# A change to a kernel

A Trainium2 kernel in Tile for eight cores. Each change is traced through the code before it is run; then its result is given, and at the end why.

## The inputs

From the reference program:

~~~python
D_MODEL = 1024
BATCH = 1
SEQ = 256
DEPTH = 2
N_MIXERS = 2
N_NSA_LAYERS = (DEPTH + 1) // 2
N_HG_LAYERS = DEPTH // 2
EPS = 1e-6
ROPE_THETA = 10000.0
NSA_HEADS = 16
NSA_KV_GROUPS = 4
NSA_HPG = NSA_HEADS // NSA_KV_GROUPS
NSA_HEAD_DIM = D_MODEL // NSA_HEADS
NSA_Q_W = NSA_HEADS * NSA_HEAD_DIM
NSA_KV_W = NSA_KV_GROUPS * NSA_HEAD_DIM
NSA_IN = 2 * NSA_Q_W + 6 * NSA_KV_W + 3 * NSA_HEADS
CMP_BLOCK = 32
CMP_STRIDE = 16
CMP_HIDDEN = 4 * NSA_HEAD_DIM
SEL_BLOCK = 64
SEL_TOPK = 16
WINDOW = 512
NSA_QBLOCK = 128
HG_EXPAND = 128
HG_HEADS = D_MODEL // HG_EXPAND
HG_KDIM = HG_EXPAND
HG_VDIM = D_MODEL // HG_HEADS
HG_K_W = HG_HEADS * HG_KDIM
HG_V_W = HG_HEADS * HG_VDIM
HG_IN = 2 * HG_K_W + 2 * HG_V_W
HG_CHUNK = 64
kernel_name = "nsa_hgrn2_interleaved_hybrid"
_drawn_inputs = setup_float32
def setup_float32(seed: int = 0) -> dict:
    key = jax.random.key(0)
    ks = jax.random.split(key, 16)
    nrm = lambda k, shape: jax.random.normal(k, shape, jnp.float32)
    w = lambda k, shape, fan_in: nrm(k, shape) * fan_in ** -0.5
    hd = NSA_HEAD_DIM
    return {
        "x": nrm(ks[0], (BATCH, SEQ, D_MODEL)),
        "norm_w": 1.0 + 0.01 * nrm(ks[1], (DEPTH, D_MODEL)),
        "nsa_w_in": w(ks[2], (N_NSA_LAYERS, D_MODEL, NSA_IN), D_MODEL),
        "nsa_pe_k": 0.02 * nrm(ks[3], (N_NSA_LAYERS, CMP_BLOCK, hd)),
        "nsa_pe_v": 0.02 * nrm(ks[4], (N_NSA_LAYERS, CMP_BLOCK, hd)),
        "nsa_wk1": w(ks[5], (N_NSA_LAYERS, CMP_BLOCK * hd, CMP_HIDDEN), CMP_BLOCK * hd),
        "nsa_wk2": w(ks[6], (N_NSA_LAYERS, CMP_HIDDEN, hd), CMP_HIDDEN),
        "nsa_wv1": w(ks[7], (N_NSA_LAYERS, CMP_BLOCK * hd, CMP_HIDDEN), CMP_BLOCK * hd),
        "nsa_wv2": w(ks[8], (N_NSA_LAYERS, CMP_HIDDEN, hd), CMP_HIDDEN),
        "nsa_w_out": w(ks[9], (N_NSA_LAYERS, NSA_Q_W, D_MODEL), NSA_Q_W),
        "hg_w_in": w(ks[10], (N_HG_LAYERS, D_MODEL, HG_IN), D_MODEL),
        "hg_lb_logits": 0.5 * nrm(ks[11], (DEPTH, HG_K_W)),
        "hg_norm": 1.0 + 0.01 * nrm(ks[12], (N_HG_LAYERS, HG_V_W)),
        "hg_w_out": w(ks[13], (N_HG_LAYERS, HG_V_W, D_MODEL), HG_V_W),
        "final_norm": 1.0 + 0.01 * nrm(ks[14], (D_MODEL,)),
    }
def setup_float32(seed=0):
    import zlib
    import numpy as np
    out = dict(_drawn_inputs(seed))
    spreads = {}
    factors = {'norm_w': 6.819,
     'nsa_pe_k': 8.0,
     'nsa_pe_v': 32.893,
     'hg_norm': 60.462,
     'final_norm': 33.144}
    for name, (base, spread) in spreads.items():
        noise = np.random.default_rng([zlib.crc32(name.encode()), seed]).standard_normal(out[name].shape)
        drawn = base * np.exp(spread * noise) if base else spread * noise
        out[name] = __import__('jax').numpy.asarray(drawn.astype(out[name].dtype))
    for name, factor in factors.items():
        out[name] = (out[name] * factor).astype(out[name].dtype)
    return out
def setup_inputs():
    return {k: jnp.asarray(v).astype(jnp.bfloat16) for k, v in setup_float32(0).items()}
~~~

## The kernel

This version passes the check below. Parts that the changes do not touch are left out, as marked.

~~~python
import numpy as np
import ml_dtypes
import concourse.bass as bass
from concourse import mybir
from concourse.masks import make_identity
from concourse.replica_groups import PhysicalAddress, get_dma_mask_from_physical, logical_to_physical_core_id
AF = mybir.ActivationFunctionType
ALU = mybir.AluOpType
AX = mybir.AxisListType
BF = mybir.dt.bfloat16
F32 = mybir.dt.float32
ET = mybir.EngineType
G8 = [list(range(8))]
NEG = -1.0e30
def input_shard_spec():
    return {}
def _consts():
    p = np.arange(128)
    c = {}
    ident = np.eye(128)
    causal = np.where(p[None, :] <= p[:, None], 0.0, NEG)
    pat = (p[:, None] % 32 == p[None, :] % 32) * 1.0
# ... lines 23 to 39 left out
    cc = np.tile(np.cos(angc), (4, 1)) * 0.125**0.5
    sc = np.concatenate([-np.sin(angc), np.sin(angc)] * 2, 0) * 0.125**0.5
    c["F"] = np.concatenate([rt.reshape(128, -1), cc, sc, (p[:, None] // 32 == np.arange(4)[None, :]) * 1.0], 1).astype(np.float32)
    sel = np.zeros((8, 128, 2, 32))
    for j in range(8):
        for par in range(2):
            for b in range(16):
                tok = 16 * b + 2 * j + par
                sel[j, tok % 128, tok // 128, par * 16 + b] = 1.0
    c["S"] = sel.reshape(1024, 64).astype(ml_dtypes.bfloat16)
    sumsel = (p[:, None] % 16 == n[None, :]).astype(np.float32)
    vm = np.zeros((128, 2))
    for r in range(32):
        vm[r, r // 16] = 1.0
    M = np.zeros((2, 128, 8, 128))
    D = np.zeros((2, 128, 8, 128))
    for tau in range(2):
        for li in range(8):
            m = 128 >> li
            for a in range(128):
                g = 128 * tau + a
                blk = (g // (2 * m)) * 2 * m
                refi = blk + m - 1
                s = 128 * tau + p
                if g <= refi:
                    M[tau, :, li, a] = (s > g) & (s <= refi)
                    D[tau, a, li, a] = 1.0
                else:
                    M[tau, :, li, a] = (s > refi) & (s <= g)
    assert np.array_equal(M[0, :, 1:], M[1, :, 1:]) and np.array_equal(D[0, :, 1:], D[1, :, 1:])
    fm = np.zeros((128, 5, 32))
    for i, m in enumerate((8, 4, 2, 1)):
        s = p[:, None] % 32
        q = np.arange(32)[None, :]
        fm[:, i] = (s // (2 * m) == q // (2 * m)) & ((s // m) % 2 == 0) & ((q // m) % 2 == 1)
    fm[:, 4] = p[:, None] % 32 == np.arange(32)[None, :]
    bm = np.zeros((128, 4, 32))
    for j in range(4):
        bm[32 * j : 32 * j + 32, j] = 1.0
    c["H"] = np.concatenate([M[0].reshape(128, 1024), M[1][:, 0], fm.reshape(128, 160), bm.reshape(128, 128)], 1).astype(
        ml_dtypes.bfloat16
    )
    assert np.array_equal(D[0], ident[:, None, :] * (1 - M[0]))
    c["B"] = np.concatenate([sumsel, vm], 1).astype(ml_dtypes.bfloat16)
    return c
def kernel(tc, ins, outs):
    with tc.manual_schedule(engines={ET.PE, ET.SP, ET.Activation, ET.DVE}):
        _body(tc, ins, outs)
def _body(tc, ins, outs):
    nc = tc.nc
    C = _consts()
    dA = nc.inline_tensor(C["A"], name="cst_a")
    dF = nc.inline_tensor(C["F"], name="cst_f")
    dS = nc.inline_tensor(C["S"], name="cst_s")
    dH = nc.inline_tensor(C["H"], name="cst_h")
    dB = nc.inline_tensor(C["B"], name="cst_b")
    NF = C["F"].shape[1]
    NH = C["H"].shape[1]
    x = ins["x"]
    W = ins["nsa_w_in"]
    WH = ins["hg_w_in"]
    out = outs[0]
    sy = nc.sync
    act = nc.scalar
    dve = nc.vector
    pool = nc.gpsimd
    pe = nc.tensor
    pid = nc.sync.partition_id()
    grp = pid // 2
    with tc.sbuf_pool(name="sb", bufs=1) as sb, tc.tile_pool(name="ps", bufs=1, space=bass.MemoryType.PSUM) as ps:
        def T(name, shape, dt=BF):
            return sb.tile(list(shape), dt, name=name, tag=name)
        def P(bank, name, shape, dt=F32):
            return ps.tile(list(shape), dt, name=name, tag="bank" + bank)
        xn = T("xn", [128, 2, 1024])
        act.dma_start(out=xn[:, 0, :], in_=x[0, 0:128, :])
        cA = T("cA", [128, 448])
        vec = T("vec", [16, 128])
        act.dma_start(out=vec[:], in_=ins["norm_w"][:, :].rearrange("l (k p) -> (l k) p", p=128))
        ident = T("ident", [128, 128])
        make_identity(nc, ident[:])
        ident = ident[:]
        causal = cA[:, 128:256]
        act.dma_start(out=xn[:, 1, :], in_=x[0, 128:256, :])
        act.preload_act_table_set("natural_log_exp_and_others")
        Wk = W[0].rearrange("(k p) c -> p k c", p=128)
        wqk = T("wqk", [128, 8, 4, 64])
        selt = T("selt", [128, 2, 32])
        for kh in range(2):
            ks_ = slice(4 * kh, 4 * kh + 4)
            sy.dma_start(
                out=wqk[:, ks_, 0:2, :].rearrange("p k a c -> p k (a c)"), in_=Wk[:, ks_, bass.ds(pid * 128, 128)]
            )
            for b in range(2):
                sy.dma_start(out=wqk[:, ks_, 2 + b, :], in_=Wk[:, ks_, bass.ds(grp * 64 + 1536 + 512 * b, 64)])
            if kh == 0:
                sy.dma_start(out=selt[:].rearrange("p a b -> p (a b)"), in_=dS[bass.ds(pid * 128, 128), :])
        cF = T("cF", [128, NF], F32)
        rope = cF[:, 0:256].rearrange("p (t a d) -> p t a d", t=2, a=2)
        csc = cF[:, 256:288].rearrange("p (i n) -> p i n", i=2)
        rmask = cF[:, 288:292]
        wkc = T("wkc", [128, 8, 512])
        sy.dma_start(out=wkc[:, 0:4, :], in_=Wk[:, 0:4, 1024:1536])
        sy.dma_start(out=cF[:], in_=dF[:, :])
        sy.dma_start(out=wkc[:, 4:8, :], in_=Wk[:, 4:8, 1024:1536])
        pev = T("pev", [4, 128])
        for i, nm_ in enumerate(("nsa_pe_k", "nsa_pe_v")):
            sy.dma_start(
                out=pev[2 * i : 2 * i + 2, :],
                in_=ins[nm_][0].rearrange("c d -> (c d)").rearrange("(a r) -> a r", a=2)[:, bass.ds(pid * 128, 128)],
            )
        sy.dma_start(out=cA[:, 128:448], in_=dA[:, 128:448])
        cB = T("cB", [128, 18])
        sy.dma_start(out=cB[:], in_=dB[:, :])
        sumsel = cB[:, 0:16]
        w1 = T("w1", [128, 2, 2, 256])
        for kv, nm_ in enumerate(("nsa_wk1", "nsa_wv1")):
            sy.dma_start(
                out=w1[:, kv, :, :],
                in_=ins[nm_][0].rearrange("(a r) f -> r a f", a=2)[bass.ds(pid * 128, 128), :, :],
            )
        wvz = T("wvz", [128, 8, 262])
        sy.dma_start(out=wvz[:, :, 134:262], in_=Wk[:, :, bass.ds(pid * 128 + 2608, 128)])
        sy.dma_start(out=wvz[:, :, 128:134], in_=Wk[:, :, bass.ds(pid * 6 + 2560, 6)])
        w2 = T("w2", [128, 2, 2, 64])
        for kv, nm_ in enumerate(("nsa_wk2", "nsa_wv2")):
            sy.dma_start(out=w2[:, kv, :, :], in_=ins[nm_][0].rearrange("(a p) f -> p a f", p=128))
        for b in range(2):
            sy.dma_start(out=wvz[:, :, 64 * b : 64 * b + 64], in_=Wk[:, :, bass.ds(grp * 64 + 1792 + 512 * b, 64)])
        wo = T("wo", [128, 8, 1024])
        wov = ins["nsa_w_out"][0].rearrange("(k p) c -> p k c", p=128)
        def load_wo(k):
            return sy.dma_start(out=wo[:, k : k + 2, :], in_=wov[:, k : k + 2, :])
        xs = T("xs", [128, 256])
        for j in range(4):
            sy.dma_start(out=xs[32 * j : 32 * j + 32, :], in_=x[0, bass.ds(pid * 32, 32), 256 * j : 256 * j + 256])
        gated1 = load_wo(0)
        load_wo(2)
        lbl = T("lbl", [128, 2, 128])
        gnb = T("gnb", [128, 128])
        fnb = T("fnb", [128, 256])
        for l in range(2):
            sy.dma_start(out=lbl[:, l, :], in_=ins["hg_lb_logits"][l : l + 1, bass.ds(pid * 128, 128)].to_broadcast([128, 128]))
        lbc = T("lbc", [128, 2])
        for l in range(2):
            sy.dma_start(out=lbc[:, l : l + 1], in_=ins["hg_lb_logits"][l, bass.ds(pid * 128, 128)].unsqueeze(1))
        load_wo(4)
        load_wo(6)
        whg = T("whg", [128, 4, 8, 128])
        WHv = WH[0].rearrange("(k p) c -> p k c", p=128)
        def load_whg(i, off, k0=0, k1=8):
            return sy.dma_start(out=whg[:, i, k0:k1, :], in_=WHv[:, k0:k1, bass.ds(pid * 128 + off, 128)])
        cH = T("cH", [128, NH])
        Mx = cH[:, 0:1024].rearrange("p (l a) -> p l a", l=8)
        M1 = cH[:, 1024:1152]
        fmask = cH[:, 1152:1312].rearrange("p (l a) -> p l a", l=5)
        bmask = cH[:, 1312:1440].rearrange("p (j a) -> p j a", j=4)
        load_whg(0, 1024)
        gated2 = load_whg(1, 0)
        load_whg(3, 2048, 0, 4)
        gated3 = load_whg(3, 2048, 4, 8)
        sy.dma_start(out=cH[:], in_=dH[:, :])
        load_whg(2, 3072)
        sy.dma_start(out=gnb[:], in_=ins["hg_norm"][0:1, bass.ds(pid * 128, 128)].to_broadcast([128, 128]))
        wh = T("wh", [128, 8, 1024])
        whv = ins["hg_w_out"][0].rearrange("(k p) c -> p k c", p=128)
        gated4 = None
        for k in range(0, 8, 2):
            ld = sy.dma_start(out=wh[:, k : k + 2, :], in_=whv[:, k : k + 2, :])
            gated4 = gated4 or ld
        for j in range(4):
            sy.dma_start(
                out=fnb[32 * j : 32 * j + 32, :],
                in_=ins["final_norm"][256 * j : 256 * j + 256].unsqueeze(0).to_broadcast([32, 256]),
            )
        def gate(dma, inst):
            tc.add_manual_dep(
                dma.ins if hasattr(dma, "ins") else dma,
                (inst.ins if hasattr(inst, "ins") else inst).name,
                mybir.DependencyInfo(mybir.DependencyClass.Sync, mybir.DependencyReason.DATA),
                reason="load after the exchange",
            )
        zer = T("zer", [128, 512])
        dve.memset(zer[:], 0.0)
        oal = T("oal", [128, 8, 256])
        dve.memset(oal[:], 0.0)
        epsb = T("epsb", [128, 1], F32)
        pool.memset(epsb[:], 1e-6)
        vbd = T("vbd", [32, 2, 64])
        kbd = T("kbd", [128, 2, 2, 16], F32)
        pool.memset(kbd[:], 0.0)
        klr = T("klr", [128, 2, 2, 4, 2, 16])
        pool.memset(klr[:], 0.0)
        Dx = T("Dx", [128, 128])
        onef = T("onef", [128, 128])
        pool.memset(onef[:], 1.0)
        identf = T("identf", [128, 128], F32)
        pool.tensor_copy(identf[:], ident)
        pool.tensor_scalar(Dx[:], ident, -1.0, None, ALU.mult)
        def warm(n, w=512, bank="H"):
            wjunk = P(bank, "wjunk", [128, 512])
            for _ in range(n):
                pe.matmul(wjunk[:, 0:w], lhsT=zer[:, 0:128], rhs=zer[:, 0:w], start=True, stop=True)
        warm(6)
        xT = [P("ABEF"[i], f"xT{i}", [128, 2, 256], BF) for i in range(4)]
        hi = T("hi", [128, 8, 256])
        lo = T("lo", [128, 8, 256])
        vps = P("G", "vps", [128, 16], BF)
        vT = T("vT", [128, 16], F32)
        ss0 = T("ss0", [128, 2], F32)
        sq = T("sq", [128, 2, 1024])
        ms0 = T("ms0", [128, 2], F32)
        r0 = T("r0", [128, 2], F32)
        nr0 = T("nr0", [128, 2], F32)
        dve.scalar_tensor_tensor(sq[:, 0, :], xn[:, 0, :], 1.0, xn[:, 0, :], ALU.mult, ALU.mult, accum_out=ss0[:, 0:1])
        act.activation(sq[:, 1, :], xn[:, 1, :], AF.Square, accum_out=ss0[:, 1:2])
        for tau in range(2):
            if tau == 1:
                pe.transpose(vps[:], vec[:], ident[0:16, 0:16])
                dve.tensor_copy(vT[:], vps[:])
            for k in (0, 4, 1, 5, 2, 6, 3, 7):
                pe.transpose(xT[k % 4][:, k // 4, 128 * tau : 128 * tau + 128], xn[:, tau, 128 * k : 128 * k + 128], ident)
        qkp = [P("C", "qkp0", [128, 256]), P("D", "qkp1", [128, 256])]
        def qkproj(k):
            src = xT[k % 4][:, k // 4, :]
            act.activation(hi[:, k, :], src, AF.Copy, scale=vT[:, k : k + 1])
            dve.scalar_tensor_tensor(lo[:, k, :], src, vT[:, k : k + 1], hi[:, k, :], ALU.mult, ALU.subtract)
            qkmm(hi, k)
            if k:
                qkmm(lo, k - 1)
        def qkmm(h, k):
            for tau in range(2):
                pe.matmul(
                    qkp[tau][:],
                    lhsT=h[:, k, 128 * tau : 128 * tau + 128],
                    rhs=wqk[:, k, :, :].rearrange("p a c -> p (a c)"),
                    start=(k == 0 and h is hi),
                    stop=(k == 7 and h is lo),
                )
        selr = T("selr", [128, 2, 32])
        hs = T("hs", [128, 8, 32])
        peT = T("peT", [128, 4])
        rr = T("rr", [128, 2, 2, 64], F32)
        for k in range(3):
            qkproj(k)
        act.activation(ms0[:], ss0[:], AF.Ln, scale=1.0 / 1024, bias=epsb[:])
        act.activation(r0[:], ms0[:], AF.Exp, scale=-0.5)
        qkproj(3)
        act.activation(nr0[:], r0[:], AF.Copy, scale=-1.0)
        for tau in range(2):
            dve.tensor_scalar(selr[:, tau, :], selt[:, tau, :], r0[:, tau : tau + 1], None, ALU.mult)
        qkproj(4)
        hsp = P("G", "hsp", [128, 8, 32])
        for k in range(8):
            for tau in range(2):
                pe.matmul(hsp[:, k, :], lhsT=xn[:, tau, 128 * k : 128 * k + 128], rhs=selr[:, tau, :], start=tau == 0, stop=tau == 1)
        for k in range(5, 8):
            qkproj(k)
        qkmm(lo, 7)
        dve.tensor_tensor(hs[:], hsp[:], vT[:, 0:8].unsqueeze(2).to_broadcast([128, 8, 32]), ALU.mult)
        for tau in range(2):
            dve.tensor_scalar(
                rr[:, tau, :, :].rearrange("p a d -> p (a d)"),
                rope[:, tau, :, :].rearrange("p a d -> p (a d)"),
                r0[:, tau : tau + 1],
                None,
                ALU.mult,
            )
        r0d = T("r0d", [128, 2, 128])
        for tau in range(2):
            pool.tensor_scalar(r0d[:, tau, :], identf[:], r0[:, tau : tau + 1], None, ALU.mult)
        pvp = P("H", "pvp", [128, 4], BF)
        def pe_rows():
            pe.transpose(pvp[:], pev[:], ident[0:4, 0:4])
            return lambda: dve.tensor_copy(peT[:], pvp[:])
        qc = T("qc", [128, 2, 4, 64], F32)
        qs = T("qs", [128, 2, 4, 64], F32)
        qkd = T("qkd", [128, 2, 5, 64], F32)
        qkT = T("qkT", [128, 3, 2, 128], F32)
        def rotate(tau):
            src = qkp[tau][:].rearrange("p (a d) -> p a d", a=4)
            dve.tensor_tensor(qc[:, tau, :, :], src, rr[:, tau, 0, :].unsqueeze(1).to_broadcast([128, 4, 64]), ALU.mult)
            for hf in range(2):
                dve.tensor_tensor(
                    qs[:, tau, :, 32 * hf : 32 * hf + 32],
                    src[:, :, 32 - 32 * hf : 64 - 32 * hf],
                    rr[:, tau, 1, 32 * hf : 32 * hf + 32].unsqueeze(1).to_broadcast([128, 4, 32]),
                    ALU.mult,
                )
            dve.tensor_tensor(qkd[:, tau, 0:4], qc[:, tau], qs[:, tau], ALU.add)
            dve.tensor_tensor(qkd[:, tau, 4], qc[:, tau, 2], qs[:, tau, 2], ALU.add)
        def transp(tau):
            pT = P("AB"[tau], f"pT{tau}", [128, 3, 128])
            for i, a in enumerate((0, 2, 3)):
                pe.transpose(pT[:, i, :], qkd[:, tau, a : a + 2, :].rearrange("p a d -> p (a d)"), identf[:])
            act.activation(qkT[:, :, tau, :], pT[:], AF.Copy, scale=0.125**0.5)
        nm = T("nm", [128, 2, 2, 2], F32)
        ls = T("ls", [128, 2, 3, 2], F32)
        pr = T("pr", [128, 2, 2, 3, 128])
        sbk = {}
        def score_mm(tau, a):
            for b in range(2):
                for h in range(2):
                    hp = slice(64 * h, 64 * h + 64)
                    pe.matmul(
                        sbk[tau][h][:, b, 128 * a : 128 * a + 128],
                        lhsT=qkT[hp, 0, tau, :],
                        rhs=qkT[hp, 1 + (b ^ h), a, :],
                        start=False,
                        stop=True,
                        skip_group_check=True,
                    )
        def score_mask(tau):
            for h in range(2):
                pe.matmul(
                    sbk[tau][h][:, :, 128 * tau : 128 * tau + 128],
                    lhsT=ident,
                    rhs=causal.unsqueeze(1).to_broadcast([128, 2, 128]),
                    start=True,
                    stop=False,
                    skip_group_check=True,
                )
        def score_banks(tau):
            nk = 128 * (tau + 1)
            sbk[tau] = [P("CA"[tau], f"s{tau}0", [128, 2, nk]), P("ED"[tau], f"s{tau}1", [128, 2, nk])]
        def rowmax(tau, h):
            dve.tensor_reduce(nm[:, tau, h, :], sbk[tau][h][:], axis=AX.X, op=ALU.max, negate=True)
        def probs(tau, h):
            for b in range(2):
                dst = pr[:, b, h, 0, :] if tau == 0 else pr[:, b, h, 1:3, :].rearrange("p a k -> p (a k)")
                act.activation(
                    dst,
                    sbk[tau][h][:, b, :],
                    AF.Exp,
                    bias=nm[:, tau, h, b : b + 1],
                    accum_out=ls[:, tau, 1 + b, h : h + 1],
                )
        kcs = T("kcs", [128, 2, 2, 2, 16])
        h1s = T("h1s", [128, 512])
        h1r = T("h1r", [128, 512])
        def comp_kv():
            kcp = P("E", "kcp", [128, 2, 2, 2, 16])
            for kv in range(2):
                for gp in range(2):
                    for k in range(8):
                        pe.matmul(
                            kcp[:, kv, gp, :, :].rearrange("p a b -> p (a b)"),
                            lhsT=wkc[:, k, 256 * kv + 128 * gp : 256 * kv + 128 * gp + 128],
                            rhs=hs[:, k, :],
                            start=k == 0,
                            stop=k == 7,
                        )
            act.copy(kcs[:], kcp[:])
        def comp_rows():
            klr6 = klr[:].rearrange("p a v (gp g2) u b -> p a (v gp) g2 u b", g2=2)
            for par in range(2):
                for g2 in range(2):
                    for a in range(2):
                        src = kcs[64 * g2 : 64 * g2 + 64, :, :, par, a:16].rearrange("p v gp b -> p (v gp) b")
                        src = src.unsqueeze(2).to_broadcast([64, 4, 2, 16 - a])
                        dst = klr6[64 * par : 64 * par + 64, a, :, g2, :, 0 : 16 - a]
                        if g2 == 0:
                            dve.tensor_copy(dst, src)
                        elif par == 0:
                            act.copy(dst, src)
                        else:
                            pool.tensor_copy(dst, src)
        def comp_h1():
            h1p = P("G", "h1p", [128, 2, 256])
# ... lines 409 to 419 left out
            gate(gated1, act.copy(h1s[:], h1p[:].rearrange("p a b -> p (a b)")))
            with tc.collective(replica_groups=G8, shared_outs=[h1r[:]], sems=1) as cc:
                (recv,) = cc.sems
                inc = cc.remote_dma_broadcast_einops(h1r[:], h1s[:], remote_sem=recv, rearrange="R (S b) f -> S (R b) f")
                cc.wait_inc(recv, inc, acquire=[h1r[:]])
        vsb = T("vsb", [128, 2, 2, 64])
        eg = T("eg", [128, 2, 6], F32)
# ... lines 427 to 430 left out
        def r0_rows():
            rbp = P("F", "rbp", [128, 256])
            for tau in range(2):
                pe.matmul(rbp[:, 128 * tau : 128 * tau + 128], lhsT=onef[:], rhs=r0d[:, tau, :], start=True, stop=True)
            return lambda: act.copy(r0b[:], rbp[:])
        zTp = [None]
        def z_mm(kh):
            if kh == 0:
                zTp[0] = P("E", "zTp", [128, 256])
            for k in range(4 * kh, 4 * kh + 4):
                pe.matmul(zTp[0][:], lhsT=wvz[:, k, 134:262], rhs=hi[:, k, :], start=k == 0, stop=k == 7)
        def z_row():
            dve.tensor_tensor(zr[:], zTp[0][:], r0b[:], ALU.mult)
        def z_a():
            act.activation(ez[:], zr[:], AF.Exp, scale=-1.0)
        def z_b():
            dve.tensor_scalar(ez[:], ez[:], 1.0e17, 1.0, ALU.min, ALU.add)
        def z_c():
            act.activation(ez[:], ez[:], AF.Ln)
        def z_d():
            act.activation(ez[:], ez[:], AF.Exp, scale=-1.0)
        vp = [None, None]
        def v_mm(tau):
            vp[tau] = P("FB"[tau], f"v{tau}", [128, 134])
            for k in range(8):
                pe.matmul(
                    vp[tau][:],
                    lhsT=hi[:, k, 128 * tau : 128 * tau + 128],
                    rhs=wvz[:, k, 0:134],
                    start=k == 0,
                    stop=k == 7,
                )
        def v_out(tau):
            dve.tensor_scalar(
                vsb[:, tau, :, :].rearrange("p b d -> p (b d)"), vp[tau][:, 0:128], r0[:, tau : tau + 1], None, ALU.mult
            )
        def gate_exp(tau):
            act.activation(eg[:, tau, :], vp[tau][:, 128:134], AF.Exp, scale=nr0[:, tau : tau + 1])
        def gates_a():
            pool.tensor_scalar(eg[:], eg[:], 1.0e17, 1.0, ALU.min, ALU.add)
        ptt = T("ptt", [128, 12, 128])
        pt0 = ptt[:, 0:4, :]
        pt1 = ptt[:, 4:12, :]
        ptpa = [None]
        def ptrans0():
            ptpa[0] = P("C", "ptp0", [128, 8, 128], BF)
            for h in range(2):
                for b in range(2):
                    pe.transpose(ptpa[0][:, 2 * h + b, :], pr[:, b, h, 0, :], ident)
        def ptrans1(h):
            dst = ptpa[0][:, 4:8, :] if h == 0 else P("A", "ptp1", [128, 4, 128], BF)[:]
            for b in range(2):
                for a in range(2):
                    pe.transpose(dst[:, 2 * b + a, :], pr[:, b, h, 1 + a, :], ident)
            if h == 0:
                return lambda: dve.tensor_copy(ptt[:, 0:8, :], ptpa[0][:])
            return lambda: act.copy(ptt[:, 8:12, :], dst)
        w2d = T("w2d", [128, 2, 2, 2, 64])
        thh = T("thh", [128, 4, 16], F32)
# ... lines 490 to 495 left out
        def w2_dup():
            src = w2[:, 0, :, :].unsqueeze(2)
            dve.tensor_copy(w2d[:, :, 0, :, :], src.to_broadcast([128, 2, 2, 64]))
            for hf in range(2):
                dve.tensor_copy(
                    w2d[:, :, 1, :, 32 * hf : 32 * hf + 32],
                    src[:, :, :, 32 - 32 * hf : 64 - 32 * hf].to_broadcast([128, 2, 2, 32]),
                )
        h1Tp = [None]
        def cmp_h_mm():
            h1Tp[0] = h1T = P("G", "h1T", [128, 4, 16])
            for i in range(4):
                pe.matmul(h1T[:, i, :], lhsT=h1r[:, 128 * i : 128 * i + 128], rhs=sumsel, start=True, stop=True)
        def cmp_h_exp():
            act.activation(thh[:], h1Tp[0][:], AF.Exp, scale=-1.0)
        def cmp_h_clamp():
            dve.tensor_scalar(thh[:], thh[:], 1.0e17, 1.0, ALU.min, ALU.add)
        def cmp_h_ln():
            act.activation(thh[:], thh[:], AF.Ln)
        def cmp_h_sig():
            act.activation(thh[:], thh[:], AF.Exp, scale=-1.0)
        def cmp_h_mul():
            dve.tensor_tensor(hsi[:], thh[:], h1Tp[0][:], ALU.mult)
            for dup in range(2):
                pool.tensor_copy(hsd[:, :, dup, :], hsi[:, 2:4, :])
        kbs = T("kbs", [128, 2, 16], F32)
        def cmp_kv():
# ... lines 523 to 532 left out
            def rot():
                for h in range(2):
                    hp = slice(64 * h, 64 * h + 64)
                    dve.tensor_tensor(kbd[hp, :, h, :], cmp[hp], csc[hp], ALU.mult)
# ... lines 537 to 567 left out
            def soft_a():
                dve.tensor_reduce(mc[:], scp[:], axis=AX.X, op=ALU.max)
            def soft_b():
                dve.scalar_tensor_tensor(
                    scm[:].rearrange("p t h n -> p (t h) n"),
                    mc[:].rearrange("p t h -> p (t h)").unsqueeze(2).to_broadcast([128, 4, 16]),
                    -1.0e28,
                    scp[:].rearrange("p t h n -> p (t h) n"),
                    ALU.max,
                    ALU.subtract,
                )
            return soft_a, soft_b
        def cmp_exp():
            act.activation(pc[:], scm[:], AF.Exp, scale=-1.0)
        pcp = [None]
        def cmp_probs(copy):
            if copy:
                act.copy(pcT[:], pcp[0][:])
                return
            pcp[0] = P("H", "pcp", [32, 2, 128], BF)
            for tau in range(2):
                pe.transpose(pcp[0][:, tau, :], pc[:, tau, :, :].rearrange("p h n -> p (h n)"), ident)
        def cmp_sums():
            dve.tensor_reduce(ls[:, :, 0, :], pc[:], axis=AX.X, op=ALU.add)
# ... lines 592 to 595 left out
        def coef_mul():
            pool.tensor_tensor(cf[:, :, 1:3, :], ls[:, :, 1:3, :], egv[:, :, 1:3, :], ALU.mult)
        def coef_inv():
            dve.reciprocal(cf[:, :, 1:3, :], cf[:, :, 1:3, :])
        def coef_cmp_mul():
            dve.scalar_tensor_tensor(cf[:, :, 0, :], ls[:, :, 0, :], 1.0e-20, egv[:, :, 0, :], ALU.max, ALU.mult)
        def coef_cmp_inv():
            dve.reciprocal(cf[:, :, 0, :], cf[:, :, 0, :])
        def pv(tau):
            op_ = P("CF"[tau], f"op{tau}", [128, 2, 2, 64])
            for b in range(2):
                for h in range(2):
                    ap = op_[:, b, h, :]
                    if tau == 0:
                        pe.matmul(ap, lhsT=pt0[:, 2 * h + b, :], rhs=vsb[:, 0, b, :], start=True, stop=True, skip_group_check=True)
                    else:
                        for a in range(2):
                            pe.matmul(
# ... lines 614 to 633 left out
        def cmp_out():
            opc = P("D", "opc", [128, 2, 2, 64])
            for tau in range(2):
                pe.matmul(
                    opc[:, tau, :, :].rearrange("p h d -> p (h d)"), lhsT=pcT[:, tau, :], rhs=vbd[:].rearrange("p h d -> p (h d)"),
                    start=True, stop=True, skip_group_check=True,
                )
            return lambda: dve.tensor_tensor(og3[:, :, 0, :, :], opc[:], cf[:, :, 0, :].unsqueeze(3).to_broadcast([128, 2, 2, 64]), ALU.mult)
# ... lines 642 to 708 left out
        z_d()
        pool.tensor_tensor(szT[:], zr[:], ez[:], ALU.mult)
        coef_cmp_mul()
        cmp_probs(True)
# ... lines 713 to 720 left out
        ogr = T("ogr", [128, 8, 32])
        with tc.collective(replica_groups=G8, shared_outs=[ogr[:]], sems=1) as cc:
            (recv,) = cc.sems
            inc = cc.remote_dma_broadcast_einops(ogr[:], ogT[:], remote_sem=recv, rearrange="R p S t -> S p R t")
            cc.wait_inc(recv, inc, acquire=[ogr[:]])
        pat = T("pat", [128, 128], F32)
        act.copy(pat[:], cA[:, 256:384])
# ... lines 728 to 730 left out
        dve.tensor_tensor(dl[:], lbl[:, 0, :], lbl[:, 1, :], ALU.subtract)
        dve.tensor_scalar(dl[:], dl[:], 40.0, -40.0, ALU.min, ALU.max)
        act.activation(dle[:], dl[:], AF.Exp)
        act.activation(dle[:], dle[:], AF.Ln, bias=1.0)
# ... lines 735 to 738 left out
        dve.tensor_tensor(dcl[:], lbc[:, 0:1], lbc[:, 1:2], ALU.subtract)
        dve.tensor_scalar(dcl[:], dcl[:], 40.0, -40.0, ALU.min, ALU.max)
        act.activation(dce[:], dcl[:], AF.Exp, scale=-1.0)
        act.activation(dce[:], dce[:], AF.Ln, bias=1.0)
# ... lines 743 to 763 left out
        def row_ss(name, ys):
            junk = T("junk_" + name, [128, 2, 128], F32)
            ss = T("ss_" + name, [128, 2], F32)
            return ss, lambda hf: act.activation(junk[:, hf, :], ys[hf][:], AF.Square, accum_out=ss[:, hf : hf + 1])
        def row_rstd(name, bank, ss, n):
            sp = P(bank, "sp_" + name, [128, 1])
            for hf in range(2):
                pe.matmul(sp[:], lhsT=pat[:], rhs=ss[:, hf : hf + 1], start=hf == 0, stop=hf == 1)
            ln = T("ln_" + name, [128, 1], F32)
            act.activation(ln[:], sp[:], AF.Ln, scale=1.0 / n, bias=epsb[:])
            r = T("r_" + name, [128, 1], F32)
            return r, act.activation(r[:], ln[:], AF.Exp, scale=-0.5)
# ... lines 776 to 782 left out
        def h1_cols(c2):
            pe.transpose(hTp[c2][:], x1b[:, 128 * c2 : 128 * c2 + 128], ident)
            dve.tensor_tensor(
                h1Ts[:, c2],
                hTp[c2][:].rearrange("p (j t) -> p j t", j=4),
                g1[:, c2, :].unsqueeze(2).to_broadcast([128, 4, 32]),
                ALU.mult,
            )
# ... lines 791 to 799 left out
        gate(gated3, r1_i)
        with tc.collective(replica_groups=G8, shared_outs=[hal[0][:], hal[1][:], rsl[:]], sems=3) as cc:
            incs = []
            for c2 in range(2):
                incs.append(
                    cc.remote_dma_broadcast_einops(
                        hal[c2][:].rearrange("p r j t -> p r (j t)"),
                        h1Ts[:, c2].rearrange("p j t -> p (j t)"),
                        remote_sem=cc.sems[c2],
                        repeat="R p f -> S p R f",
                    )
                )
            incs.append(cc.remote_dma_broadcast_einops(rsl[:], r1[:], remote_sem=cc.sems[2], repeat="R p f -> S p R f"))
            for c2 in range(2):
                cc.wait_inc(cc.sems[c2], incs[c2], acquire=[hal[c2][:]])
            cc.wait_inc(cc.sems[2], incs[2], acquire=[rsl[:]])
        for c2 in range(2):
            cs = slice(128 * c2, 128 * c2 + 128)
# ... lines 818 to 846 left out
        for j in range(2, 4):
            act.copy(halT[:, 1, j], halv[1][:, j])
        def proj(dst, i, tau, j0=0, j1=4):
            for j in range(j0, j1):
                for c2 in range(2):
                    pe.matmul(
                        dst[:, tau, :],
                        lhsT=halT[:, c2, j, 4 * tau : 4 * tau + 4, :].rearrange("p r t -> p (r t)"),
                        rhs=whg[:, i, 2 * j + c2, :],
                        start=tau == 0 and c2 == 0 and j == 0,
                        stop=c2 == 1 and j == 3,
                        skip_group_check=True,
                    )
        for tau in range(2):
            proj(qp, 1, tau)
        for tau in range(2):
            proj(vp1, 3, tau, 0, 2)
        for tau in range(2):
            proj(vp1, 3, tau, 2, 4)
        ac = P("H", "ac", [128, 3, 128])
        pe.matmul(ac[:, 0:2, :], lhsT=zer[:, 0:128], rhs=zer[:, 0:256], start=True, stop=False, skip_group_check=True)
        fc = T("fc", [128, 2, 128], F32)
        fe = T("fe", [128, 2, 128], F32)
        fL = T("fL", [128, 2, 128], F32)
        t2 = T("t2", [128, 2, 128], F32)
        L2 = T("L2", [128, 2, 128], F32)
        lnk = T("lnk", [128, 2, 128])
        lgf = T("lgf", [128, 2, 128])
        qcl = T("qcl", [128, 2, 128], F32)
        qe = T("qe", [128, 2, 128], F32)
        qn = T("qn", [128, 2, 128])
        qsil = T("qsil", [128, 2, 128])
        nrs1 = T("nrs1", [128, 2], F32)
        pool.tensor_scalar(nrs1[:], rs1[:], -1.0, None, ALU.mult)
        ze = T("ze", [128, 2, 128], F32)
        szg = T("szg", [128, 2, 128])
        for tau in range(2):
            fcl = dve.tensor_scalar(fc[:, tau, :], fp[tau][:], rs1[:, tau : tau + 1], -40.0, ALU.mult, ALU.max)
            act.activation(fe[:, tau, :], fc[:, tau, :], AF.Exp, scale=-1.0)
        gate(gated4, fcl)
        for tau in range(2):
            dve.tensor_tensor(t2[:, tau, :], fe[:, tau, :], lb[:], ALU.mult)
        for tau in range(2):
            act.activation(fL[:, tau, :], fe[:, tau, :], AF.Ln, bias=1.0)
            act.activation(L2[:, tau, :], t2[:, tau, :], AF.Ln, bias=1.0)
            pool.tensor_tensor(lnk[:, tau, :], fc[:, tau, :], fL[:, tau, :], ALU.add)
        for tau in range(2):
            dve.tensor_scalar(qcl[:, tau, :], qp[:, tau, :], rs1[:, tau : tau + 1], -40.0, ALU.mult, ALU.max)
        for tau in range(2):
            dve.tensor_tensor(lgf[:, tau, :], L2[:, tau, :], fL[:, tau, :], ALU.subtract)
        for tau in range(2):
            act.activation(qe[:, tau, :], qcl[:, tau, :], AF.Exp, scale=-1.0)
        for tau in range(2):
            act.activation(qe[:, tau, :], qe[:, tau, :], AF.Ln, bias=1.0)
        for tau in range(2):
            act.activation(qe[:, tau, :], qe[:, tau, :], AF.Exp, scale=-1.0)
        E = T("E", [128, 2, 8, 128])
        Q = T("Q", [128, 2, 8, 128])
        Ed = T("Ed", [128, 2, 128])
        def exponents(half, tau):
            xp = P("EFAB"[2 * half + tau], f"xp{half}{tau}", [128, 4, 128])
            lv = slice(4 * half, 4 * half + 4)
            if tau == 1 and half == 0:
                pe.matmul(xp[:, 0, :], lhsT=lgf[:, 1, :], rhs=M1, start=True, stop=True, skip_group_check=True)
                pe.matmul(xp[:, 1:4, :], lhsT=lgf[:, 1, :], rhs=Mx[:, 1:4, :], start=True, stop=False, skip_group_check=True)
            else:
                pe.matmul(xp[:], lhsT=lgf[:, tau, :], rhs=Mx[:, lv, :], start=True, stop=False, skip_group_check=True)
            for li in range(4):
                m = 128 >> (4 * half + li)
                if m == 128:
                    if tau == 0:
                        pe.matmul(xp[:, li, :], lhsT=lnk[:, tau, :], rhs=Dx[:], start=False, stop=True, skip_group_check=True)
                    continue
                pe.matmul(
                    xp[:, li, :].rearrange("p (n two m) -> p n two m", two=2, m=m)[:, :, 0, :],
                    lhsT=lnk[:, tau, :],
                    rhs=Dx[:].rearrange("p (n two m) -> p n two m", two=2, m=m)[:, :, 0, :],
                    start=False,
                    stop=True,
                    skip_group_check=True,
                )
            act.activation(E[:, tau, lv, :], xp[:], AF.Exp)
        def queries(half, tau):
            lv = slice(4 * half, 4 * half + 4)
            dve.tensor_tensor(
                Q[:, tau, lv, :], E[:, tau, lv, :], qsil[:, tau, :].unsqueeze(1).to_broadcast([128, 4, 128]), ALU.mult
            )
        exponents(0, 0)
        exponents(0, 1)
        exponents(1, 0)
        qtp = P("C", "qtp", [128, 2, 128], BF)
        for tau in range(2):
            dve.tensor_tensor(qn[:, tau, :], qcl[:, tau, :], qe[:, tau, :], ALU.mult)
            pe.transpose(qtp[:, tau, :], qn[:, tau, :], ident)
        dve.tensor_scalar(qsil[:], qtp[:], omlb[:, 0:1], None, ALU.mult)
        exponents(1, 1)
        xd = P("C", "xd", [128, 2, 128])
        for tau in range(2):
            pe.matmul(xd[:, tau, :], lhsT=lnk[:, tau, :], rhs=Dx[:], start=True, stop=True)
        for tau in range(2):
            proj(zp, 2, tau)
        gz = T("gz", [128, 2, 128], F32)
        vh = T("vh", [128, 2, 128])
        act.activation(Ed[:], xd[:], AF.Exp)
        for tau in range(2):
            act.activation(vh[:, tau, :], vp1[:, tau, :], AF.Copy, scale=rs1[:, tau : tau + 1])
        for tau in range(2):
            act.activation(ze[:, tau, :], zp[:, tau, :], AF.Exp, scale=nrs1[:, tau : tau + 1])
        queries(0, 0)
        queries(0, 1)
        queries(1, 0)
        queries(1, 1)
        acs = T("acs", [128, 3, 128])
        pe.matmul(ac[:, 2, :], lhsT=E[:, 0, 0, :], rhs=Q[:, 1, 0, :], start=True, stop=True, skip_group_check=True)
        for li, m in ((1, 64), (2, 32), (3, 16)):
            for tau in range(2):
                for s0 in range(0, 128, 2 * m):
                    pe.matmul(
                        ac[s0 : s0 + m, tau, s0 + m : s0 + 2 * m],
                        lhsT=E[:, tau, li, s0 : s0 + m],
                        rhs=Q[:, tau, li, s0 + m : s0 + 2 * m],
                        start=False,
                        stop=True,
                        skip_group_check=True,
                    )
        act.copy(acs[:], ac[:])
        fms = T("fms", [128, 2, 5, 32])
        ssh = T("ssh", [128, 2], F32)
        lnh = T("lnh", [128, 2], F32)
        rsh = T("rsh", [128, 2], F32)
        hos = T("hos", [128, 2, 128], F32)
        o2 = T("o2", [128, 2, 128])
        o2T = T("o2T", [128, 8, 32])
        for tau in range(2):
            fi = P("FB"[tau], f"fi{tau}", [128, 5, 32])
            for i in range(5):
                for j in range(4):
                    w = slice(32 * j, 32 * j + 32)
                    if i < 4:
                        l, r = E[:, tau, 4 + i, w], Q[:, tau, 4 + i, w]
                    else:
                        l, r = Ed[:, tau, w], qsil[:, tau, w]
                    pe.matmul(fi[w, i, :], lhsT=l, rhs=r, start=True, stop=True, skip_group_check=True)
            dve.tensor_tensor(fms[:, tau], fi[:], fmask, ALU.mult)
        dve.tensor_scalar(ze[:], ze[:], 1.0e17, 1.0, ALU.min, ALU.add)
        act.activation(ze[:], ze[:], AF.Ln)
        act.activation(ze[:], ze[:], AF.Exp, scale=-1.0)
        for tau in range(2):
            dve.scalar_tensor_tensor(gz[:, tau, :], zp[:, tau, :], rs1[:, tau : tau + 1], gnb[:], ALU.mult, ALU.mult)
        dve.tensor_tensor(szg[:], gz[:], ze[:], ALU.mult)
        rsd = T("rsd", [128, 2, 128])
        ho = [P("A", "ho0", [128, 128]), P("C", "ho1", [128, 128])]
        for tau in range(2):
            for i in range(5):
                for j in range(4):
                    w = slice(32 * j, 32 * j + 32)
                    pe.matmul(
                        ho[tau][w, :], lhsT=fms[w, tau, i, :], rhs=vh[w, tau, :], start=i == 0, stop=False, skip_group_check=True
                    )
        for tau in range(2):
            if tau == 1:
                pe.matmul(ho[tau][:], lhsT=acs[:, 2, :], rhs=vh[:, 0, :], start=False, stop=False, skip_group_check=True)
            pe.matmul(ho[tau][:], lhsT=acs[:, tau, :], rhs=vh[:, tau, :], start=False, stop=True, skip_group_check=True)
            act.activation(hos[:, tau, :], ho[tau][:], AF.Square, accum_out=ssh[:, tau : tau + 1])
            dve.tensor_tensor(o2[:, tau, :], ho[tau][:], szg[:, tau, :], ALU.mult)
        act.activation(lnh[:], ssh[:], AF.Ln, scale=1.0 / 128, bias=epsb[:])
        act.activation(rsh[:], lnh[:], AF.Exp, scale=-0.5)
        dve.tensor_scalar(rsd[:, 0, :], ident, rsh[:, 0:1], None, ALU.mult)
        act.activation(rsd[:, 1, :], ident, AF.Copy, scale=rsh[:, 1:2])
        warm(4)
        for tau in range(2):
            o2p = P("BE"[tau], f"o2p{tau}", [128, 128])
            pe.matmul(o2p[:], lhsT=o2[:, tau, :], rhs=rsd[:, tau, :], start=True, stop=True)
            (dve.tensor_copy if tau == 0 else act.copy)(o2T[:, 4 * tau : 4 * tau + 4, :].rearrange("p a b -> p (a b)"), o2p[:])
        o2r = T("o2r", [128, 8, 32])
        with tc.collective(replica_groups=G8, shared_outs=[o2r[:]], sems=1) as cc:
            (recv,) = cc.sems
            inc = cc.remote_dma_broadcast_einops(o2r[:], o2T[:], remote_sem=recv, rearrange="R p S t -> S p R t")
            cc.wait_inc(recv, inc, acquire=[o2r[:]])
        x2 = out_proj("FA", "y2", o2r, wh, 5, [x1b[:], x1lo[:]])
        x2f = T("x2f", [128, 2, 128], F32)
        r2_ss, r2_sq = row_ss("r2", x2)
        for hf in range(2):
            r2_sq(hf)
            dve.tensor_tensor(x2f[:, hf, :], x2[hf][:], fnb[:, 128 * hf : 128 * hf + 128], ALU.mult)
        r2, _ = row_rstd("r2", "G", r2_ss, 1024)
        ob = T("ob", [128, 256])
        x2w = x2f[:].rearrange("p a c -> p (a c)")
        act.activation(ob[:, 176:256], x2w[:, 176:256], AF.Copy, scale=r2[:])
        dve.tensor_scalar(ob[:, 0:176], x2w[:, 0:176], r2[:], None, ALU.mult)
        parts = [oal[32 * j : 32 * j + 32] for j in range(4)]
        with tc.collective(replica_groups=G8, shared_outs=parts, sems=4) as cc:
            for arm in tc.SwitchCoreId([ET.Pool], n=256):
                rank = arm.logical % 8
                node = arm.node_id_4
                def phys(r):
                    return logical_to_physical_core_id(arm.logical - rank + r, node)
                root = PhysicalAddress.from_phys(phys(0), node_id=node)
                for j in range(4):
                    cc.remote_dma(
                        parts[j][:, rank, :],
                        ob[32 * j : 32 * j + 32, :],
                        remote_sem=cc.sems[j],
                        pid=root.pnc,
                        routing_id=root.rid,
                        dma_engine_mask=get_dma_mask_from_physical(arm.pa.phys, root.phys),
                    )
                if rank == 0:
                    total = sum(get_dma_mask_from_physical(phys(r), root.phys).bit_count() for r in range(8))
                    for j in range(4):
                        cc.wait_inc(cc.sems[j], total, acquire=[parts[j]])
        ov = out[0].rearrange("(r t) (j c) -> j t r c", t=32, c=256)
        for j in range(4):
            (act if j == 2 else sy).dma_start(out=ov[j], in_=oal[32 * j : 32 * j + 32, :, :])
~~~

## The check

Each version is built for the chip and then run in the instruction-level simulator with its race detector on. The run must end, and the outputs must be finite and agree with the reference within bounds. A version can fail by a data race, a semaphore race, a deadlock, NaN or inf, wrong values, a read of memory that it has not written, or a refusal by the build. The simulator fills memory that was never written with NaN and refuses most reads of bytes that still belong to an earlier tile. Tile gives a tile its slot at its first write; tiles of one tag take their slots in the order in which the code first writes them, while other ready work may be reordered; a deadlock over slots is found when the kernel is built.

## Change 1, to the kernel above

~~~diff
--- before.py
+++ after.py
@@ -222,6 +222,7 @@
         zer = T("zer", [128, 512])
         dve.memset(zer[:], 0.0)
         oal = T("oal", [128, 8, 256])
+        oal2 = T("oal2", [32, 8, 512])
         dve.memset(oal[:], 0.0)
         epsb = T("epsb", [128, 1], F32)
         pool.memset(epsb[:], 1e-6)
@@ -1034,27 +1035,29 @@
         x2w = x2f[:].rearrange("p a c -> p (a c)")
         act.activation(ob[:, 176:256], x2w[:, 176:256], AF.Copy, scale=r2[:])
         dve.tensor_scalar(ob[:, 0:176], x2w[:, 0:176], r2[:], None, ALU.mult)
-        parts = [oal[32 * j : 32 * j + 32] for j in range(4)]
-        with tc.collective(replica_groups=G8, shared_outs=parts, sems=4) as cc:
+        parts = [oal[0:32], oal[32:64], oal2[:]]
+        with tc.collective(replica_groups=G8, shared_outs=parts, sems=3) as cc:
             for arm in tc.SwitchCoreId([ET.Pool], n=256):
                 rank = arm.logical % 8
                 node = arm.node_id_4
                 def phys(r):
                     return logical_to_physical_core_id(arm.logical - rank + r, node)
                 root = PhysicalAddress.from_phys(phys(0), node_id=node)
+                dst = [oal[0:32, rank, :], oal[32:64, rank, :], oal2[:, rank, 0:256], oal2[:, rank, 256:512]]
                 for j in range(4):
                     cc.remote_dma(
-                        parts[j][:, rank, :],
+                        dst[j],
                         ob[32 * j : 32 * j + 32, :],
-                        remote_sem=cc.sems[j],
+                        remote_sem=cc.sems[min(j, 2)],
                         pid=root.pnc,
                         routing_id=root.rid,
                         dma_engine_mask=get_dma_mask_from_physical(arm.pa.phys, root.phys),
                     )
                 if rank == 0:
                     total = sum(get_dma_mask_from_physical(phys(r), root.phys).bit_count() for r in range(8))
-                    for j in range(4):
-                        cc.wait_inc(cc.sems[j], total, acquire=[parts[j]])
-        ov = out[0].rearrange("(r t) (j c) -> j t r c", t=32, c=256)
-        for j in range(4):
-            (act if j == 2 else sy).dma_start(out=ov[j], in_=oal[32 * j : 32 * j + 32, :, :])
+                    for j in range(3):
+                        cc.wait_inc(cc.sems[j], total * (1 + j // 2), acquire=[parts[j]])
+        ov = out[0].rearrange("(r t) c -> t r c", t=32)
+        for j in range(2):
+            sy.dma_start(out=ov[:, :, 256 * j : 256 * j + 256], in_=parts[j])
+        sy.dma_start(out=ov[:, :, 512:1024], in_=oal2[:])
~~~

### Trace

1. The diff, hunk by hunk.
 - Hunk 1: adds `oal2 = T("oal2", [32, 8, 512])`, a bf16 SBUF tile on partitions 0 to 31 under its own tag. No instruction is added beside it; `dve.memset(oal[:], 0.0)` is unchanged.
 - Hunk 2, list: `parts` goes from four slices of `oal` to `oal[0:32]`, `oal[32:64]`, `oal2[:]`, and `sems` from 4 to 3.
 - Hunk 2, sends: destinations come from `dst`, semaphore index from `min(j, 2)`.
 - Hunk 2, waits: three waits, with `total * (1 + j // 2)`.
 - Hunk 2, output: three DMAs from `sy`, with a new view of `out`. The ACT-issued store is gone.

2. Space and placement. `oal2` costs 8 * 512 * 2 = 8192 bytes per partition, and its 32-partition shape does not reduce what is reserved. The largest printed tiles are `wo` and `wh` at 16384 each, `wkc` and `whg` at 8192 each, and about a dozen of 4 KiB. The printed tiles are far below the roughly 208 KiB that the Trainium skill's SBUF page gives as usable. Some allocations lie in omitted lines, so no exact total can be formed, but nothing printed points to a shortage.

3. Shapes of the sends. Each source is `ob[32 * j : 32 * j + 32, :]`, which is [32, 256].
 - j=0: `oal[0:32, rank, :]` is [32, 256].
 - j=1: `oal[32:64, rank, :]` is [32, 256].
 - j=2: `oal2[:, rank, 0:256]` is [32, 256], from `ob` partitions 64 to 95 into partitions 0 to 31.
 - j=3: `oal2[:, rank, 256:512]`, from partitions 96 to 127.
 A DMA may move data between partitions, and dim 0 still steps one row on both sides. For rank 0, 3 and 7 the rows of `oal2` start at elements 0, 1536 and 3584; each rank fills 512 elements and the last ends at 4096, the row length. No two sends overlap.

4. Are the semaphore counts right? `total` sums the bit counts of the eight senders' engine masks to the root, so it stands for one DMA from each rank. Semaphores 0 and 1 each take one DMA per rank: `1 + 0 // 2` = 1 and `1 + 1 // 2` = 1. Semaphore 2 takes j=2 and j=3, and `1 + 2 // 2` = 2, so the wait is for 2 * `total`.

5. Can sharing semaphore 2 release early? The DMA page of the Trainium skill warns that two DMAs in flight on one semaphore make an intermediate value meaningless. Here the only wait on that semaphore asks for the sum of every increment both streams make, so it cannot be met before all sixteen DMAs have landed. `acquire=[parts[2]]` then covers all of `oal2`. The early-release worry closes on `total * (1 + j // 2)`.

6. Output view on the root. `out[0].rearrange("(r t) c -> t r c", t=32)` is [32, 8, 1024].
 - j=0 stores `parts[0]`, [32, 8, 256], to columns 0:256.
 - j=1 stores `parts[1]` to columns 256:512.
 - The last DMA stores `oal2[:]`, [32, 8, 512], to columns 512:1024.
 In `oal2`, columns 0:256 hold j=2 (output 512:768) and 256:512 hold j=3 (768:1024). The layout matches the old `(j c)` split, and the three destinations are disjoint, so issuing all from `sy` creates no overlap.

7. Who writes `oal2` before its first read, on each core? On the root, the sends of all eight ranks write [32, 8, 512] completely, and the wait on semaphore 2 precedes the read. On the other cores the question is separate. The destination of every send is `root`, built from `phys(0)`, that is `logical_to_physical_core_id(arm.logical - rank + 0, node)`. Rank 1 sends to core 0; so do rank 4 and rank 7. No printed send targets ranks 1 to 7.

8. Do ranks 1 to 7 skip the store? The waits sit under `if rank == 0:`. The stores `sy.dma_start(out=ov[:, :, 256 * j : 256 * j + 256], in_=parts[j])` and `sy.dma_start(out=ov[:, :, 512:1024], in_=oal2[:])` stand outside both the arm and the `with`. They are issued on every core. For rank 4, the first two read `oal[0:32]` and `oal[32:64]`, which received nothing but hold zeros from `dve.memset(oal[:], 0.0)`.

9. What does rank 4 find in `oal2`? The name appears in the allocation, in `parts`, in `dst` and in the last DMA. There is no memset of it; the only memset near it names `oal`, a different tile. Listing `oal2[:]` in `shared_outs` declares it to the collective, but declaring moves no bytes. Could it work as for `ogr`, `o2r` and `h1r`, which are also declared without a memset? Those are filled by broadcasts whose patterns deliver to every core. The last exchange is a gather to one core, so that comparison does not save `oal2`. On seven cores all 32 * 8 * 512 elements are unwritten when the store reads them.

10. Is there leftover data instead? `oal2` has a tag of its own, and nothing printed gives those bytes an earlier owner. The content is therefore the simulator's NaN fill, and it would go to columns 512 to 1023 of those cores' outputs. The primary fault is the read of unwritten memory; NaN in the outputs is its consequence.

11. Remaining places. The memset of `oal[64:128]` is now unused but harmless. The removed ACT store leaves no wait behind that anything printed depends on. On the root, no local access to `oal2` exists before the collective that could collide with the arriving writes.

12. Weighing. Sizes, counts, column mapping and root-side ordering all hold. The fault is that the zero fill covered the whole old landing buffer on every core, while the new half-buffer `oal2` has none, and the final store reads it unconditionally on ranks 1 to 7. This does not depend on schedule. The forecast is a read of never-written memory at the last `sy.dma_start`. The version would survive only if such a copy on a non-root core were neither refused nor its output examined; otherwise NaN in the output is the alternative face of the same fault.

Verdict before the run: it reads memory that it has not written, or goes out of bounds (chance of passing: 8 in 100).

### Result

The version read memory that it had not written, or went out of bounds.

~~~text
concourse.bass_interp.WorkerFailure: Worker process crashed during simulation: 2 (exit code 1), 3 (exit code 1), 4 (exit code 1), 5 (exit code 1), 6 (exit code 1), 7 (exit code 1), 8 (exit code 1)
Worker 2 raised RuntimeError: Attempt to read data for sbuf tensor oal2_186 (id: 30) accessed memory that's uninitialized
(The other workers' errors are in this exception's `raised`, and on stderr.)
~~~

## Trying a fix

Steps 8 and 9 found it. The message names `oal2_186`; its seven crashed workers, 2 to 8, match ranks 1 to 7 if workers count from one. `oal2 = T("oal2", [32, 8, 512])` needs the zero fill `oal` has, on every core, before the exchange.

~~~diff
--- before.py
+++ after.py
@@ -225,4 +225,5 @@
         oal2 = T("oal2", [32, 8, 512])
         dve.memset(oal[:], 0.0)
+        dve.memset(oal2[:], 0.0)
         epsb = T("epsb", [128, 1], F32)
         pool.memset(epsb[:], 1e-6)
~~~

The memset writes all 32 * 8 * 512 elements before the last store reads them, so ranks 1 to 7 store zeros there as they did before the change. The new risk is a local write on the root against arriving data, but `oal2[:]` stands in `shared_outs`, as the memset `oal` slices do. No space is added. The doubled count on semaphore 2 is untested so far, yet it equals every increment sent. Chance of passing: 90 in 100.

The patched version passed the check.

The run confirms that zeroing `oal2` closes the read, and that the doubled count on semaphore 2 passes; the patched version was not run on a chip. The patch cures the fault and gives up nothing of the change. The words "on every core" before the run are too wide: on rank 0 the sends of all eight ranks fill `oal2`, so only ranks 1 to 7 need the zeros. The memset still covers the unused `oal[64:128]`.

## Why change 1 failed

The deciding rule is the checker's: the bytes that a DMA stores from an SBUF tile must have been written to that tile on the core that reads them, before the read. A `cc.wait_inc` announces a count and writes no data, so an entry in `shared_outs` or `acquire=` fills nothing. Before the change the unconditional stores read `oal`, which `dve.memset(oal[:], 0.0)` had zeroed on all 128 partitions.

On a chip the root's result would be unaffected, while the other cores would store leftover SBUF bytes in columns 512 to 1023. Whether anything consumes those outputs is not printed, so harm there is unclear (not run).

The trace in hindsight. Step 9 decided it, with step 8 supplying the unconditional store.

Step 2 is false in "about a dozen of 4 KiB": the printed lines give eight tiles of 4096 bytes (`xn`, `wqk`, `oal`, `hi`, `lo`, `sq`, `E`, `Q`), plus `wvz` at 4192. Step 9 is false in "the only memset near it names `oal`": those of `zer` and `epsb` stand there as well. Neither changes the finding.

The first result settles the doubt left in step 12: the read itself is refused on non-root cores, before NaN can reach an output. Step 10 is therefore false in saying that the NaN fill would go to columns 512 to 1023 of those cores' outputs. Step 2's space judgement rested partly on left-out lines; both versions did build. The trace named no second fault, and the patched version showed none. Its pass agrees with steps 4 to 6 on the shared semaphore's count and the column mapping.

To carry over. When a gather to one core gets a new landing buffer, check that on every core that later reads the buffer the bytes read have been written first, by a local write or by data that has arrived. An entry in `shared_outs` fills nothing on cores that receive no send.
